# A change to a kernel

A Trainium2 kernel in raw Bass. Each change is traced through the code before it is run; then its result is given, and at the end why.

## The inputs

From the reference program:

~~~python
D_MODEL = 2048
BATCH = 1
SEQ = 256
DEPTH = 1
N_MIXERS = 2
N_META = 16
CONV_WIDTH = 31
HEAD_DIM = 64
N_HEADS = D_MODEL // HEAD_DIM
N_KV_HEADS = N_HEADS // 8
GROUP = N_HEADS // N_KV_HEADS
WINDOW = 128
BLOCK = 128
N_BUCKETS = 32
MAX_DISTANCE = 128
D_FF = ((8 * D_MODEL + 3 * 256 - 1) // (3 * 256)) * 256
QKV_WIDTH = (N_HEADS + 2 * N_KV_HEADS) * HEAD_DIM
RMS_EPS = 1e-6
LN_EPS = 1e-5
NEG_INF = -1e30
CHUNK = 64
FOX_HEADS = 8
FOX_HEAD_DIM = 128
FOX_WIDTH = FOX_HEADS * FOX_HEAD_DIM
Q_BLOCK = 128
FORGET_BIAS_INIT = 3.0
POOL_WINDOWS = (2, 4, 8, 16)
POOL_GROUPS = len(POOL_WINDOWS)
POOL_WIDTH = 1024
POOL_GROUP_DIM = POOL_WIDTH // POOL_GROUPS
N_BRANCHES = 2
IN_SPLITS = (
    FOX_WIDTH,
    2 * FOX_WIDTH,
    3 * FOX_WIDTH,
    3 * FOX_WIDTH + FOX_HEADS,
    3 * FOX_WIDTH + FOX_HEADS + POOL_WIDTH,
)
IN_COLS = 3 * FOX_WIDTH + FOX_HEADS + POOL_WIDTH + N_BRANCHES * D_MODEL
PEER_HEADS = 8
PEER_KEYS = 128
PEER_EXPERTS = PEER_KEYS * PEER_KEYS
def setup_inputs(seed=0):
    out = dict(first_inputs(seed))
    for name, value in second_inputs(seed + 1).items():
        if name != "x":
            out[name + "_2"] = value
    return out
def setup_inputs(seed=0):
    import zlib
    import numpy as np
    out = dict(_drawn_inputs(seed))
    spreads = {}
    factors = {'norm_ffn_post': 3.568,
     'norm1_g_2': 5.072,
     'q_norm_g_2': 8.0,
     'k_norm_g_2': 22.011,
     'pool_scale_2': 17.574,
     'norm2_g_2': 30.344}
    for name, (base, spread) in spreads.items():
        noise = np.random.default_rng([zlib.crc32(name.encode()), seed]).standard_normal(out[name].shape)
        drawn = base * np.exp(spread * noise) if base else spread * noise
        out[name] = jnp.asarray(drawn.astype(out[name].dtype))
    for name, factor in factors.items():
        out[name] = (out[name] * factor).astype(out[name].dtype)
    return out
~~~

## The kernel

This version passes the check below. Parts that the changes do not touch are left out, as marked.

~~~python
from contextlib import ExitStack, contextmanager
import numpy as np
import concourse.bass as bass
from concourse import mybir
D = 2048
T, META = 256, 16
TT = T // 128
KT = D // 128
L = META + T
FF = 5632
TAPS = 31
HEADS, HD = 8, 128
# ... lines 13 to 15 left out
PH, TOPK, NKEYS = 8, 16, 128
SLOTS = PH * TOPK
DENSE = 40
# ... lines 19 to 31 left out
COLUMNS = [("g_mix", KT), ("b_a", KT), ("b_g", KT), ("w_dw", KT * TAPS), ("b_dw", KT), ("ln_g", KT),
           ("ln_b", KT), ("g_q", 1), ("g_k", 1), ("pool_scale", 8)]
COL = {}
for _name, _n in COLUMNS:
# ... lines 36 to 43 stand in the diff
    out.update({f"full{b}": k for b, k in full.items()})
    out.update({f"empty{b}": k for b, k in empty.items()})
    if "used" in out:
        out["split"] = out["hi"] = out["used"]
        out["quad"] = out["used"] // 4
    return out
# ... lines 50 to 57 stand in the diff
    "ln": per_round(root=1, ln=7, silu=7, silu_hi=4, act=4, full=each((0, 1)), empty=each((0, 1))),
    "w_out": per_round(used=4, full={0: 1}, empty=each((0, 1))),
    "post": per_round(ssq=2, ms=2, root=2, rstd=1, xn=8, res=8, evac=8, full=each(BANKS8), empty=each(BANKS8)),
    "ffn": per_round(used=12, gate=4, hf=4, hhi=4, hlo=4, full={**each((0, 2, 4, 6), 2), **each((1, 3, 5))}, empty=each(BANKS8, 2)),
    "qk": per_round(used=4, full=each((0, 1, 2)), empty=each(range(4))),
    "forget": per_round(z_step=2, z_ln=1, logf=1, full=each((6, 7)), empty=each((6, 7))),
    "head_sums": per_round(qsq=4, root=1, rs=1, full={5: 1}, empty={5: 1}),
    "head_scales": per_round(full=each((6, 7), 4), empty=each((6, 7), 4)),
    "v": per_round(used=4, full={4: 1}, empty=each((4, 5))),
    "cum": per_round(lfb=1, full={6: 1}, empty={6: 1}),
    "score": per_round(full=each(range(4)), empty=each(range(4))),
# ... lines 69 to 84 left out
SHRINK = 2.0 ** -16
# ... lines 86 to 130 left out
    def after(self, key, k):
        base = self.base.get(key, 0)
        assert isinstance(base, int) or self.low.get(key, 0) + k > 0, (key, k)
        return base + k
# ... lines 135 to 154 left out
def two_layers(nc, stream, dense_u, taps, columns, x, meta, b_out, g_mix_post, g_ffn, g_ffn_post, g_norm1, g_norm2, w_forget,
# ... lines 156 to 158 left out
    K, Q = 1024, 32
    at = (nc.sbuf_base + 63) // 64 * 64
    names = set()
    def place(name, shape, offset, dt=f32):
        assert name not in names
        names.add(name)
        return nc.alloc_sbuf_tensor_at(name, shape, dt, offset=offset)
# ... lines 166 to 171 left out
    cols = keep("s_cols", [128, NCOLS])
    before_ident = at
    ident = keep("s_ident", [128, 128])
    before_ones = at
    ones = keep("s_ones", [128, 128])
# ... lines 177 to 182 left out
    stat = keep("s_stat", [128, 16])
# ... lines 184 to 190 left out
    at = (at + 511) // 512 * 512
    xres = keep("s_xres", [128, TT, D])
    ring0 = at
    raw = [keep(f"s_raw{i}", [128, 2048]) for i in range(4)]
    w_hi = [keep(f"s_w_hi{i}", [128, 2048], f32r) for i in range(2)]
    w_lo = [keep(f"s_w_lo{i}", [128, 2048], f32r) for i in range(2)]
    a_both = keep("s_a", [128, 2, KT, L], f32r)
    a_hi, a_lo = a_both[:, 0], a_both[:, 1]
# ... lines 199 to 205 stand in the diff
    cvg = place("s_cvg", [128, 4, CVG], S + 0)
    cacc = place("s_cacc", [128, 2, T], S + 4864)
    sig = place("s_sig", [128, 4, L], S + 6912)
    tap_blocks = [place(f"s_tap_blocks{i}", [128, 4, STEPS, Q], S + at_k * K) for i, at_k in enumerate((11, 75))]
    turned = [place(f"s_turned{i}", [128, 4, SPAN], S + 66 * K + i * 4544) for i in range(2)]
    shift = place("s_shift", [128, T], S + 15 * K)
    cvo = place("s_cvo", [128, KT, T], S + 16 * K)
    sq = place("s_sq", [128, KT, T], S + 32 * K)
    mean = place("s_mean", [128, T], S + 48 * K)
    rstd = place("s_rstd", [128, T], S + 49 * K)
# ... lines 216 to 258 left out
    NE = len(panel_early)
    score = place("s_score", [128, TT * PH, 2 * NKEYS], S + 16 * K)
    NU, NV, NW, NH, BATCH, LAG = 5, 7, 4, 4, 4, 4
# ... lines 262 to 317 left out
    put_by = nc.dram_tensor("put_by", (2, 128, D), f32, kind="Internal").ap()
    with ExitStack() as ctx:
        bank = [ctx.enter_context(nc.psum_tensor(f"bank{b}", [128, 512], f32)) for b in range(8)]
        def sem(name):
            return ctx.enter_context(nc.semaphore(name))
        raw_loaded = [sem(f"raw_loaded{i}") for i in range(4)]
        hi_ready = sem("hi_ready")
        split_ready = sem("split_ready")
        xs_late_ready = sem("xs_late_ready")
        panel_used = sem("panel_used")
        bank_full = [sem(f"bank_full{b}") for b in range(8)]
        bank_empty = [sem(f"bank_empty{b}") for b in range(8)]
        dve_passed = sem("dve_passed")
# ... lines 331 to 337 stand in the diff
        const_ready, stat_clear = sem("const_ready"), sem("stat_clear")
        evac_hi = sem("evac_hi")
        ssq_ready = sem("ssq_ready")
        ms_ready = sem("ms_ready")
        root_ready = sem("root_ready")
        rstd_ready = sem("rstd_ready")
        xs_ready = sem("xs_ready")
        meta_scaled = sem("meta_scaled")
        res_ready = sem("res_ready")
        conv_ready = sem("conv_ready")
        a_hi_ready, a_lo_ready = sem("a_hi_ready"), sem("a_lo_ready")
        taps_loaded = [sem(f"taps_loaded{i}") for i in range(2)]
        taps_used, tile_turned = sem("taps_used"), sem("tile_turned")
        sample_full, shift_ready, square_ready = sem("sample_full"), sem("shift_ready"), sem("square_ready")
# ... lines 352 to 384 left out
        def four_tiles(b):
            return bank[b][:, :].rearrange("p (a t) -> p a t", a=4)
        block = ctx.enter_context(nc.Block())
# ... lines 388 to 396 stand in the diff
            with sp.Fori(1, NPANELS // 4) as q:
                for s in range(4):
                    sp.wait_ge(panel_used, q * 4 + (s - 4 + 1 + 1))
                    sp.dma_start(raw[s][:, :], panels[bass.ds(q, 1), s].rearrange("a p n -> (a p) n"))\
                        .then_inc(raw_loaded[s], 16)
            for d in range(NE, 2 * DENSE):
                if d == DENSE:
                    sp.wait_ge(panel_used, NPANELS + 1 + DENSE)
                    sp.wait_ge(one_key_used, 4)
                    sp.dma_start(xn_late[:, :], put_by[0]).then_inc(xn_back, 16)
                    sp.wait_ge(one_key_used, 8)
                    sp.dma_start(xres_late[:, :], put_by[1]).then_inc(xres_back, 16)
                if DENSE <= d < DENSE + 2:
                    sp.wait_ge(one_key_used, 12 + 4 * (d - DENSE))
                if d < NE + 2:
                    sp.wait_ge(split_ready, NSPLITS - 3 + d - NE)
                else:
                    sp.wait_ge(panel_used, NPANELS + 1 + d + 1 - 2)
                src = dense_u[d] if d < DENSE else expert_v[(SPARSE + d - DENSE) * NKEYS:(SPARSE + d - DENSE + 1) * NKEYS, :]
                r = (d - NE) % 2
                sp.dma_start(raw[r][:, :], src).then_inc(raw_loaded[r], 16)
            for t in range(TT):
                for q in range(4):
                    sp.wait_ge(out_ready, 4 * t + q + 1)
# ... lines 421 to 423 left out
            sp.wait_ge(stored, 16 * 16 * TT)
        @block.gpsimd
        def _(pool):
            n = Counts()
            pool.memset(ident[:, :], 0.0).then_inc(pool_step, 1)
            pool.memset(ones[:, :], 1.0).then_inc(pool_step, 1)
# ... lines 430 to 440 left out
            for t in range(TT):
                pool.wait_ge(x_loaded[t], 16)
# ... lines 443 to 447 left out
                ins.then_inc(pool_step, 1)
                n.base["pool_step"] += 1
            def link(ins):
# ... lines 451 to 456 stand in the diff
                pool.dma_start(tap_blocks[k % 2][:, :, :, :].rearrange("p g m c -> p (g m c)"), taps[k]).then_inc(taps_loaded[k % 2], 16)
            pool.wait_ge(panel_used, 1 + 32 + 6)
            pool.dma_start(gffn_row[:, :], g_ffn_post.partition_broadcast(128)).then_inc(rows_loaded, 16)
# ... lines 460 to 462 left out
            for stage, times in (("norm0", 1), ("presplit", 1), ("w_in", 1), ("unsplit", 1), ("ln", 1), ("w_out", 4), ("post", 2), ("ffn", FF // 512)):
# ... lines 464 to 475 left out
            pool.wait_ge(bank_empty[3], n.after("empty3", 0))
            link(pool.memset(pin[:, :, 0:PADP], 0.0))
            for g, w in enumerate(POOL_WINDOWS):
                src, s = pin[:, 2 * g:2 * g + 2, :], 1
                own = src
                for k in range(g + 1):
                    dst = (win_a, win_b)[k % 2][:, :, :]
# ... lines 483 to 491 left out
                pool.tensor_tensor(some, some, own[:, :, PADP:], ALU.subtract).then_inc(mixed_ready, 1)
# ... lines 493 to 501 left out
            pool.dma_start(put_by[1], xres[:, 1, :]).then_inc(late_stored, 16)
# ... lines 503 to 551 left out
        def _(act):
            n = Counts()
            def col(name, k):
                return cols[:, COL[name] + k:COL[name] + k + 1]
            def split_hi(c):
                s = (c + 1) % 4
                act.wait_ge(raw_loaded[s], n.after("quad", (c + 1) // 4 + 1) * 16)
                act.wait_ge(panel_used, n.after("used", c))
                act.activation(w_hi[s % 2][:, :], raw[s][:, :], ACT.Copy).then_inc(hi_ready, 1)
            def chunk_squared(src, junk, t, c, first):
                part = slice(c * 512, (c + 1) * 512)
# ... lines 563 to 568 left out
            def root(k, width=TT):
                act.wait_ge(ms_ready, n.after("ms", k))
                act.activation(stat[:, 4:4 + width], stat[:, 4:4 + width], ACT.Sqrt).then_inc(root_ready, 1)
            def mean_root(k):
                act.wait_ge(ms_ready, n.after("ms", k))
                act.activation(stat[:, 4:4 + TT], stat[:, 0:TT], ACT.Sqrt, scale=1.0 / D, bias=stat[:, 8:9]).then_inc(root_ready, 1)
            def early_root():
                act.activation(stat[:, 10:11], stat[:, 10:11], ACT.Sqrt)
            def transposed_hi():
                for b in range(4):
                    for t in range(TT):
                        act.wait_ge(bank_full[4 * t + b], n.after(f"full{4 * t + b}", 1))
                        where = slice(t * 128, (t + 1) * 128)
                        act.activation(a_hi[:, 4 * b:4 * b + 4, where], four_tiles(4 * t + b), ACT.Copy).then_inc(evac_hi, 1)
            with n.rounds(act, "norm0"):
                act.wait_ge(stat_clear, 1)
                act.activation(stat[:, 7:8], stat[:, 7:8], ACT.Sqrt)
                def own_root(k, rows, c):
                    act.wait_ge(ssq_ready, n.after("ssq", k))
                    act.activation(stat[rows, 4 + c:5 + c], stat[rows, c:c + 1], ACT.Sqrt, scale=1.0 / D, bias=stat[rows, 8:9])\
                        .then_inc(root_ready, 1)
                act.wait_ge(meta_loaded, 16)
                act.activation(meta_junk[:, :], meta_sb[:, :], ACT.Square,
                               accum_out=stat[0:META, 2:3]).then_inc(ssq_ready, 1)
# ... lines 593 to 613 stand in the diff
                if k >= 2:
                    act.wait_ge(taps_used, k - 1)
                for x in range(8 * part, 8 * part + 8):
                    g, s = x // SHIFTS, x % SHIFTS
                    ins = act.activation(turned[k % 2][s * Q:(s + 1) * Q, g, :], cvg[g * Q:(g + 1) * Q, j, META + s:META + s + SPAN], ACT.Copy)
                if part or k == NTURNED - 1:
                    ins.then_inc(tile_turned, 1)
            def conv_squared(first, last):
                act.wait_ge(conv_ready, last)
                act.activation(sq[:, first:last, :], cvo[:, first:last, :], ACT.Square).then_inc(square_ready, 1)
            def first_split(c):
                s = (c + 1) % 4
                act.wait_ge(raw_loaded[s], 16)
                act.activation(w_hi[s % 2][:, :], raw[s][:, :], ACT.Copy).then_inc(hi_ready, 1)
# ... lines 628 to 639 stand in the diff
                first_split(2)
                for i in range(4):
                    for p in range(8):
                        if p % 2 == 0 and i + p:
                            gate_sigmoid(*divmod(4 * i + p // 2 - 1, 4))
                        if (i, p) == (1, 0):
                            act.wait_ge(sample_full, 1)
                            act.activation(shift[:, :], bank[2][:, 0:T], ACT.Copy, scale=1.0 / 256).then_inc(shift_ready, 1)
# ... lines 648 to 659 left out
                act.activation(cacc[:, 1, :], bank[5][:, 0:T], ACT.Copy, scale=1.0 / Q).then_inc(bank_empty[5], 1)
            def late_split(s):
                act.wait_ge(raw_loaded[s], n.after("quad", 1) * 16)
                act.activation(w_hi[s % 2][:, :], raw[s][:, :], ACT.Copy).then_inc(hi_ready, 1)
# ... lines 664 to 668 left out
            with n.rounds(act, "ln"):
                act.wait_ge(bank_empty[1], n.after("empty1", 1))
                act.activation(rstd[:, :], rstd[:, :], ACT.Sqrt, bias=stat[:, 9:10]).then_inc(root_ready, 1)
                for m in range(7):
# ... lines 673 to 677 left out
                    if m > 4:
                        act.wait_ge(silu_ready, n.after("silu", m + 1))
                        act.activation(a_hi[:, some, 0:T], sq[:, some, :], ACT.Copy).then_inc(silu_hi, 1)
                for g in range(2):
                    some = slice(4 * g, 4 * g + 4)
                    act.activation(a_hi[:, some, 0:T], sq[:, some, :], ACT.Copy).then_inc(silu_hi, 1)
# ... lines 684 to 696 left out
            rows_squared(3).then_inc(ssq_ready, 1)
            def post(base):
# ... lines 699 to 704 left out
                ins.then_inc(ssq_ready, 1)
# ... lines 706 to 709 left out
            def hidden_hi(blk):
                for f in range(2 * blk, 2 * blk + 2):
                    act.wait_ge(hf_ready, n.after("hf", f + 1))
                    act.activation(h_hi[:, f, :], hf[:, f, :], ACT.Copy).then_inc(hhi_ready, 1)
# ... lines 714 to 734 left out
            with n.rounds(act, "ffn"):
# ... lines 736 to 740 left out
                ins.then_inc(ssq_ready, 1)
            with n.rounds(act, "post"):
                post(12)
            def copies_out(i, dst, offset):
                for j in range(4):
                    if j < 3:
                        act.wait_ge(bank_full[j], n.after(f"full{j}", 1))
                    else:
                        act.wait_ge(panel_used, n.after("used", 4))
                    act.activation(dst[:, bass.ds(i * 4 + j, 1), offset:offset + T].rearrange("p a t -> p (a t)"),
                                   bank[j][:, 0:T], ACT.Copy).then_inc(bank_empty[j], 1)
            def heads_squared(i):
                act.wait_ge(bank_empty[3], n.after("empty3", 0))
                act.activation(qsq[:, 4 * i:4 * i + 4, :], qk[:, 4 * i:4 * i + 4, :], ACT.Square).then_inc(qsq_ready, 1)
# ... lines 755 to 763 left out
            def log_sigmoid():
                with n.rounds(act, "forget"):
                    act.wait_ge(bank_full[6], n.after("full6", 1))
                    act.activation(four_z[:, :], bank[6][:, 0:T], ACT.Copy).then_inc(bank_empty[6], 1)
                    split_hi(0)
                    split_hi(1)
                    act.wait_ge(bank_empty[7], n.after("empty7", 1))
                    act.activation(fg[:, 1, :], fg[:, 0, :], ACT.Abs).then_inc(z_step, 1)
                    act.wait_ge(z_step, n.after("z_step", 1))
                    act.activation(fg[:, 1, :], fg[:, 1, :], ACT.Exp, scale=-1.0).then_inc(z_step, 1)
                    act.wait_ge(z_step, n.after("z_step", 2))
                    act.activation(fg[:, 2, :], fg[:, 1, :], ACT.Ln, bias=1.0).then_inc(z_ln, 1)
# ... lines 776 to 790 left out
            for r in range(2):
                with n.rounds(act, "v"):
                    for c in range(4):
                        split_hi(c)
                    for t in range(TT):
                        if t == 0:
                            act.wait_ge(bank_full[4], n.after("full4", 1))
                        else:
                            act.wait_ge(panel_used, n.after("used", 4))
# ... lines 800 to 802 left out
            def exponentials():
                with n.rounds(act, "softmax"):
                    act.wait_ge(negmax_ready, n.after("negmax", 1))
                    for h in range(HEADS):
                        act.activation(lg0[:, h, :], lg0[:, h, :], ACT.Exp, bias=negmax[:, h:h + 1],
                                       accum_out=den[:, h:h + 1])
                        ins = act.activation(lg1[:, h, :], lg1[:, h, :], ACT.Exp, bias=negmax[:, HEADS + h:HEADS + h + 1],
                                             accum_out=den[:, HEADS + h:HEADS + h + 1])
# ... lines 811 to 901 left out
            def score_banks(two):
                with n.rounds(act, "keys_6" if two % 2 else "keys_4"):
                    for t in range(TT):
                        b = 4 + (2 * two + t) % 4
                        act.wait_ge(bank_full[b], n.after(f"full{b}", 1))
                        rows = score_row(t * PH + 2 * two)
# ... lines 908 to 942 left out
            def one_spread(g, q, s):
                own = slice(q * Q, (q + 1) * Q)
                return act.activation(spread[g % NW][s * Q:(s + 1) * Q, q, :], shifted[own, :], ACT.Copy,
                                      scale=hid[g % NH][own, s:s + 1])
# ... lines 947 to 955 left out
            def gelu_of(g, some):
                act.activation(gelu[g % NH][:, some], adot[g % NH][:, some], ACT.Gelu_apprx_tanh, scale=1.0 / SHRINK).then_inc(gelu_ready, 1)
# ... lines 958 to 974 left out
            def slots_transposed(t):
                act.wait_ge(bank_full[6 + t], slots_full[t])
                act.activation(slots_t[t][:, :], bank[6 + t][:, 0:3 * SLOTS], ACT.Copy).then_inc(bank_empty[6 + t], 1)
# ... lines 978 to 988 left out
            def one_keys(f):
# ... lines 990 to 993 left out
                four = key_four(f)
                for e in range(4):
                    token = (4 * f + e) % 128
                    ins = act.activation(four[:, e * NKEYS:(e + 1) * NKEYS], iota_f[:, :], ACT.Abs, scale=-1.0,
                                         bias=slots_t[t][:, SLOTS + token:SLOTS + token + 1])
                ins.then_inc(distance_ready, 1)
                act.wait_ge(distance_ready, f + 1)
                act.activation(four, four, ACT.Relu, scale=-1.0, bias=1.0).then_inc(one_key_ready, 1)
# ... lines 1002 to 1037 left out
        def _(dve):
            n = Counts()
            def col(name, k):
                return cols[:, COL[name] + k:COL[name] + k + 1]
# ... lines 1042 to 1046 left out
            def link(ins):
                step(ins)
                settled()
# ... lines 1050 to 1054 left out
            def mean_square(k, width=TT):
                dve.wait_ge(ssq_ready, n.after("ssq", k))
                dve.tensor_scalar(stat[:, 4:4 + width], stat[:, 0:width], 1.0 / D, RMS_EPS, ALU.mult, ALU.add)\
                    .then_inc(ms_ready, 1)
            def inverse(k, width=TT):
                dve.wait_ge(root_ready, n.after("root", k))
                dve.reciprocal(stat[:, 4:4 + width], stat[:, 4:4 + width]).then_inc(rstd_ready, 1)
            def mean_sum(k, first):
                dve.wait_ge(ssq_ready, n.after("ssq", k))
                dve.tensor_reduce(stat[:, 0:TT], parts[:, first:first + 8].rearrange("p (t c) -> p t c", t=TT), AX.X, ALU.add)\
                    .then_inc(ms_ready, 1)
            def transposed_lo(b):
                for t in range(TT):
                    dve.wait_ge(evac_hi, n.after("evac", 2 * b + t + 1))
                    where = slice(t * 128, (t + 1) * 128)
                    four = slice(4 * b, 4 * b + 4), where
                    dve.tensor_tensor(a_lo[:, *four], four_tiles(4 * t + b), a_hi[:, *four].bitcast(f32), ALU.subtract)\
                        .then_inc(bank_empty[4 * t + b], 1)
            dve.memset(stat[:, 8:9], RMS_EPS)
            dve.memset(stat[:, 9:10], LN_EPS)
            dve.memset(stat[:, 10:11], 1.0)
            dve.memset(stat[:, 0:8], 1.0).then_inc(stat_clear, 1)
            dve.wait_ge(const_ready, 3)
            link(dve.tensor_copy(inv_count[:, :], inv_count_i[:, :]))
            dve.reciprocal(inv_count[:, :], inv_count[:, :]).then_inc(counts_ready, 1)
            with n.rounds(dve, "norm0"):
                def own_inverse(k, rows, c):
# ... lines 1082 to 1117 stand in the diff
                    dve.wait_ge(bank_empty[2 * j], n.after(f"empty{2 * j}", i + 1))
                for tap in range(first, end):
                    w = feature("w_dw", i, j, TAPS, tap)
                    u = cvg[:, j, META + tap:META + tap + T]
                    acc = cacc[:, tap % 2, :]
                    if tap == 0:
                        step(dve.tensor_scalar(acc, u, w, feature("b_dw", i, j), ALU.mult, ALU.add))
                        continue
                    if tap == 1:
                        step(dve.scalar_tensor_tensor(acc, u, w, shift[:, :], ALU.mult, ALU.subtract) if i else
# ... lines 1128 to 1135 left out
            def turned_out(k):
                i, j = TURNED_TILES[k]
                dve.wait_ge(taps_used, k + 1)
                if k:
                    dve.scalar_tensor_tensor(cvo[:, 4 * i + j, :], bank[2 * j][:, 0:T], feature("b_dw", i, j), shift[:, :],
                                             ALU.add, ALU.subtract).then_inc(conv_ready, 1)
                else:
                    dve.tensor_scalar(cvo[:, 4 * i + j, :], bank[2 * j][:, 0:T], feature("b_dw", i, j), None, ALU.add).then_inc(conv_ready, 1)
# ... lines 1144 to 1190 left out
            def silu_lo(m):
                some = slice(4 * ((m + 2) % 4), 4 * ((m + 2) % 4) + 4)
                dve.wait_ge(silu_hi, n.after("silu_hi", m + 1))
                dve.tensor_tensor(a_lo[:, some, 0:T], sq[:, some, :], a_hi[:, some, 0:T].bitcast(f32), ALU.subtract).then_inc(act_ready, 1)
            with n.rounds(dve, "ln"):
                dve.wait_ge(bank_full[0], n.after("full0", 1))
                dve.tensor_scalar(mean[:, :], bank[0][:, 0:T], 1.0 / D, None, ALU.mult).then_inc(bank_empty[0], 1)
                dve.wait_ge(bank_empty[0], n.after("empty0", 1))
# ... lines 1199 to 1203 left out
                dve.wait_ge(root_ready, n.after("root", 1))
# ... lines 1205 to 1220 left out
            for i in range(4):
                with n.rounds(dve, "w_out"):
# ... lines 1223 to 1225 left out
                    for t in range(TT):
                        if t == 0:
                            dve.wait_ge(bank_full[0], n.after("full0", 1))
                        else:
                            dve.wait_ge(panel_used, n.after("used", 4))
                        part = slice(i * 512, (i + 1) * 512)
                        dve.tensor_tensor(yrow[:, t, part], bank[t][:, :], bout_row[:, part], ALU.add).then_inc(bank_empty[t], 1)
# ... lines 1233 to 1235 left out
            def normed_chunk(dst, row, c):
                part = slice(c * 512, (c + 1) * 512)
# ... lines 1238 to 1240 left out
            def post(row, pre_row):
                def gains(t, c):
                    part = slice(c * 512, (c + 1) * 512)
# ... lines 1244 to 1248 left out
                dve.wait_ge(root_ready, n.after("root", 1))
# ... lines 1250 to 1254 left out
                for c in range(4):
                    part = slice(c * 512, (c + 1) * 512)
# ... lines 1257 to 1263 left out
                dve.wait_ge(rstd_ready, n.after("rstd", 1))
# ... lines 1265 to 1273 left out
            def ffn(first, last=False):
                def halves_added(dst, b, used, k):
                    if b % 2:
                        dve.wait_ge(panel_used, n.after("used", used))
# ... lines 1278 to 1306 left out
                for b in range(8):
# ... lines 1308 to 1312 left out
                    dst = yrow[:, t, c * 512:(c + 1) * 512]
# ... lines 1314 to 1506 left out
            for i in range(4):
                with n.rounds(dve, "w_out_2"):
# ... lines 1509 to 1511 left out
                    for t in range(TT):
# ... lines 1513 to 1516 left out
                        dst = xres[:, t, i * 512:(i + 1) * 512]
# ... lines 1518 to 1542 left out
            def best_keys(th, half):
                keys_of = slice(half * NKEYS, (half + 1) * NKEYS)
                part = slice(half * TOPK, (half + 1) * TOPK)
# ... lines 1546 to 1581 left out
            def dot(k):
# ... lines 1583 to 1588 left out
                for h in range(2):
                    half = slice(h * D // 2, (h + 1) * D // 2)
                    ins = dve.tensor_tensor_reduce(out=u_slot[r][:, half], in0=u_slot[r][:, half],
                                                   in1=xn_late[:, half] if t else xn[:, 0, half],
                                                   scale=SHRINK, scalar=0.0, op0=ALU.mult, op1=ALU.add,
                                                   accum_out=halfdot[g % NH][:, h * BATCH + s:h * BATCH + s + 1])
# ... lines 1595 to 1602 left out
            def one_keys_2(m):
# ... lines 1604 to 1608 left out
                columns = [slots_t[m // 16][:, kind * SLOTS + first:kind * SLOTS + first + 8].unsqueeze(2).to_broadcast([128, 8, DENSE])
# ... lines 1610 to 1612 left out
                dve.tensor_tensor(eight, eight, columns[1], ALU.mult).then_inc(one_key_2_ready, 1)
# ... lines 1614 to 1701 left out
        def _(pe):
            n = Counts()
            def into(b, k):
                wait(pe, bank_empty[b], n.after(f"empty{b}", k))
# ... lines 1706 to 1725 left out
            def feature_major(banks, tokens, c0, panels, kper, k, only=None, ready=None, between=None, double=False):
                width = len(banks) * 128
                for c in only or range(panels):
                    s = panel(c0 + c)
                    for j, b in enumerate(banks):
                        for kk in range(kper):
# ... lines 1732 to 1736 left out
                            if ready and j == 0 and kt % 4 == 0:
                                pe.wait_ge(bank_empty[4 + kt // 4], ready[kt // 4])
# ... lines 1739 to 1746 left out
            def token_major(banks, only=range(4), ready=None):
                for c in only:
                    s = panel(c)
                    for t, b in enumerate(banks):
                        for kk in range(4):
# ... lines 1752 to 1757 left out
                            ins = product(bank[b][:, :], (a_hi[:, kt, tile], a_lo[:, kt, tile]),
                                          (w_hi[s][:, where], w_lo[s][:, where]), kt == 0, kt == KT - 1)
# ... lines 1760 to 1763 left out
            def tokens(k):
                return a_hi[:, k, 0:T], a_lo[:, k, 0:T]
            def both_tokens(k):
# ... lines 1767 to 1785 stand in the diff
                i, j = TURNED_TILES[k]
                pe.wait_ge(bank_empty[2 * j], n.after(f"empty{2 * j}", i + 1))
                pe.wait_ge(taps_loaded[k % 2], 16 * (k // 2 + 1))
                pe.wait_ge(tile_turned, k + 1 + (k == NTURNED - 1))
                for m in range(STEPS):
# ... lines 1791 to 1794 left out
            def group_sum(b, src, k, g, start, stop):
                return pe.matmul(bank[b][g * Q:(g + 1) * Q, 0:T], ones[:, 0:Q], src[:, k, :], start=start, stop=stop)
            n.past("presplit")
            with n.rounds(pe, "w_in"):
                for i in range(4):
                    for p in range(8):
# ... lines 1801 to 1805 left out
                        into(p, i)
                        if c < 2:
                            pe.wait_ge(raw_loaded[c], 16)
                        else:
                            s = panel(c)
# ... lines 1811 to 1816 stand in the diff
                            else:
                                ins = product(bank[p][:, 0:L], (w_hi[s][:, where], w_lo[s][:, where]), (a_hi[:, k, :], a_lo[:, k, :]),
                                              start, stop)
# ... lines 1820 to 1845 left out
            with n.rounds(pe, "ln"):
# ... lines 1847 to 1852 left out
                pe.wait_ge(conv_ready, KT - 1)
# ... lines 1854 to 1856 left out
                pe.wait_ge(conv_ready, KT)
                pe.matmul(bank[0][:, 0:T], ones[:, :], cvo[:, KT - 1, :], start=False, stop=True).then_inc(bank_full[0], 1)
                pe.wait_ge(square_ready, 7)
                pe.matmul(bank[1][:, 0:T], ones[:, :], sq[:, KT - 1, :], start=False, stop=True).then_inc(bank_full[1], 1)
# ... lines 1861 to 1873 left out
            with n.rounds(pe, "w_out"):
                plain_panels()
                token_major((0, 1), only=(2, 3), ready=lambda c, kk: kk or pe.wait_ge(act_ready, c - 1))
            with n.rounds(pe, "w_out", 3):
                token_major((0, 1), ready=lambda c, kk: kk or c > 1 or pe.wait_ge(act_ready, c + 3))
# ... lines 1879 to 1904 left out
            ready = [n.after(f"empty{b}", 0) for b in range(4, 8)]
# ... lines 1906 to 1911 left out
            ready = [n.after(f"empty{b}", 0) for b in range(4, 8)]
# ... lines 1913 to 2059 left out
            ready = [n.after(f"empty{b}", 0) for b in range(4, 8)]
# ... lines 2061 to 2080 left out
            def residual(t):
                for q in range(4):
                    for c in range(4):
                        part = slice(c * 512, (c + 1) * 512)
# ... lines 2085 to 2087 left out
            def dense_u_panel(d):
# ... lines 2089 to 2096 left out
                source = panel_early[d] if d < NE else raw[(d - NE) % 2]
# ... lines 2098 to 2117 left out
            def token_four(f):
# ... lines 2119 to 2123 left out
                four = key_four(f)
# ... lines 2125 to 2193 left out
    first = w_in.reshape(-1, 128, 2048)
# ... lines 2195 to 2243 left out
~~~

## The check

Each version is built for the chip and then run in the instruction-level simulator with its race detector on. The run must end, and the outputs must be finite and agree with the reference within bounds. A version can fail by a data race, a semaphore race, a deadlock, NaN or inf, wrong values, a read of memory that it has not written, or a refusal by the build. The simulator fills memory that was never written with NaN and refuses most reads of bytes that still belong to an earlier tile. The race detector takes semaphore waits and drains, with what follows from them, as order. Queue order serves between TensorE's matmuls and transposes, except in the row-tile case below; on another engine it does not order a compute instruction's write after an earlier compute instruction's read, whatever the distance. It also counts as data races, when nothing orders them, two engines on one PSUM bank and 32-partition quadrant, reads included; two matmuls from different row tiles of one tiling mode into one bank and quadrant; and two Pool instructions in which different Q7 cores both read or both write the same 16 partitions, the cores being counted from each operand's start partition. A wait on an engine's compute instruction covers its earlier compute instructions. Most reads of SBUF or PSUM bytes last written under another tensor's name are refused, padding included.

## Change 1, to the kernel above

~~~diff
--- before.py
+++ after.py
@@ -36,8 +36,6 @@
     COL[_name] = sum(n for _, n in COLUMNS[:len(COL)])
 NCOLS = sum(n for _, n in COLUMNS)
 BANKS8 = range(8)
-ACT_BANKS = ((0, 0), (0, 2), (1, 1))
-DVE_BANKS = ((0, 1), (0, 3), (1, 0), (1, 2), (1, 3))
 def per_round(**signals):
     full, empty = signals.pop("full", {}), signals.pop("empty", {})
     out = dict(signals)
@@ -50,8 +48,7 @@
 def each(banks, k=1):
     return {b: k for b in banks}
 PER_ROUND = {
-    "norm0": dict(per_round(ssq=3, root=3, rstd=3, xs=4, xs_late=4, full=each(BANKS8),
-                            empty={**each(BANKS8), 7: 2}), used=1),
+    "norm0": dict(per_round(ssq=3, root=3, rstd=3, full=each(BANKS8), empty={**each(BANKS8), 3: 2, 7: 2}), used=1),
     "presplit": per_round(split=-1, hi=-1),
     "w_in": per_round(used=32, conv=16, full=each((3, 5)), empty={**each(BANKS8, 4), 3: 5, 5: 5}),
     "unsplit": per_round(split=-2, hi=-2),
@@ -199,7 +196,10 @@
     S = at
     a_f = place("s_a_f", [128, KT, L], S + 32 * K)
     xs = place("s_xs", [128, TT, D], S + 16 * K)
-    xs0 = place("s_xs0", [128, TT, D], S + 0)
+    scaled_f = place("s_scaled_f", [128, KT, L], S + 0)
+    x_junk = place("s_x_junk", [128, D], S + 24 * K)
+    rows_of = place("s_rows_of", [128, TT, 128], S + 75 * K)
+    meta_rows_of = place("s_meta_rows_of", [META, META], S + 76 * K)
     meta_sb = place("s_meta", [META, D], S + 16 * K)
     meta_junk = place("s_meta_junk", [META, D], S + 66 * K)
     CVG = TAPS - 1 + L + 2
@@ -331,7 +331,9 @@
         dve_step = sem("dve_step")
         pool_step = sem("pool_step")
         x_loaded = [sem(f"x_loaded{t}") for t in range(TT)]
-        meta_loaded, cols_loaded = sem("meta_loaded"), sem("cols_loaded")
+        meta_loaded, cols_loaded, gain_loaded = sem("meta_loaded"), sem("cols_loaded"), sem("gain_loaded")
+        rows_of_ready, factors_full = sem("rows_of_ready"), sem("factors_full")
+        scaled_ready, gate_scaled, first_scaled = sem("scaled_ready"), sem("gate_scaled"), sem("first_scaled")
         rows_loaded, small_loaded, late_loaded = sem("rows_loaded"), sem("small_loaded"), sem("late_loaded")
         gpre_loaded, gnorm1_loaded = sem("gpre_loaded"), sem("gnorm1_loaded")
         row_squared = sem("row_squared")
@@ -388,9 +390,10 @@
         @block.sync
         def _(sp):
             sp.dma_start(meta_sb[:, :], meta).then_inc(meta_loaded, 16)
-            for t in range(TT):
-                sp.dma_start(xres[:, t, :], x[t * 128:(t + 1) * 128, :]).then_inc(x_loaded[t], 16)
-            sp.dma_start(cols[:, :], columns).then_inc(cols_loaded, 16)
+            sp.dma_start(xres[:, 0, :], x[0:128, :]).then_inc(x_loaded[0], 16)
+            sp.dma_start(cols[:, 0:KT], columns[:, 0:KT]).then_inc(gain_loaded, 16)
+            sp.dma_start(xres[:, 1, :], x[128:256, :]).then_inc(x_loaded[1], 16)
+            sp.dma_start(cols[:, KT:], columns[:, KT:]).then_inc(cols_loaded, 16)
             for s in range(4):
                 sp.dma_start(raw[s][:, :], stream[s]).then_inc(raw_loaded[s], 16)
             panels = stream.rearrange("(q s) p n -> q s p n", s=4)
@@ -451,6 +454,7 @@
                 step(ins)
                 pool.wait_ge(pool_step, n.base["pool_step"])
             pool.wait_ge(panel_used, 1 + 2)
+            pool.wait_ge(a_lo_ready, 4)
             for k in range(NTURNED):
                 if k >= 2:
                     pool.wait_ge(taps_used, k - 1)
@@ -593,21 +597,19 @@
                 own_root(1, slice(0, META), 2)
                 for t in range(TT):
                     act.wait_ge(x_loaded[t], 16)
-                    act.activation(xs0[:, t, :], xres[:, t, :], ACT.Square, accum_out=stat[:, t:t + 1]).then_inc(ssq_ready, 1)
+                    act.activation(x_junk[:, :], xres[:, t, :], ACT.Square, accum_out=stat[:, t:t + 1]).then_inc(ssq_ready, 1)
                     own_root(2 + t, slice(0, 128), t)
                 act.wait_ge(cols_loaded, 16)
-                for t, b in ACT_BANKS:
-                    act.wait_ge(bank_full[4 * t + b], n.after(f"full{4 * t + b}", 1))
-                    for q in range(4):
-                        k = 4 * b + q
-                        ins = act.activation(a_f[:, k, META + t * 128:META + (t + 1) * 128],
-                                             bank[4 * t + b][:, q * 128:(q + 1) * 128], ACT.Copy, scale=col("g_mix", k))
-                    ins.then_inc(bank_empty[4 * t + b], 1)
             def gate_sigmoid(i, j):
                 act.wait_ge(panel_used, n.after("used", 8 * i + 2 * j + 2))
                 if i:
                     act.wait_ge(bank_empty[2 * j], n.after(f"empty{2 * j}", i))
-                act.activation(sig[:, j, :], bank[2 * j + 1][:, 0:L], ACT.Sigmoid, bias=col("b_g", 4 * i + j)).then_inc(bank_empty[2 * j + 1], 1)
+                if (i, j) == (0, 1):
+                    act.wait_ge(bank_empty[0], n.after("empty0", 1))
+                if i + j == 0:
+                    act.wait_ge(gate_scaled, 1)
+                source = bank[2 * j + 1][:, 0:L] if i + j else sig[:, 0, :]
+                act.activation(sig[:, j, :], source, ACT.Sigmoid, bias=col("b_g", 4 * i + j)).then_inc(bank_empty[2 * j + 1], 1)
             def tile_shifts(k, part):
                 i, j = TURNED_TILES[k]
                 act.wait_ge(bank_empty[2 * j], n.after(f"empty{2 * j}", i + 1))
@@ -628,12 +630,9 @@
             shifts_in = {(i, p): (2 * i + (0 if p > 1 else -1), p % 2) for i in range(4) for p in (0, 1, 4, 5) if i or p > 1}
             shifts_in.update({(3, 6): (7, 0), (3, 7): (7, 1)})
             for g in range(4):
-                for b in (g, 4 + g):
-                    act.wait_ge(bank_empty[b], n.after(f"empty{b}", 0))
-                if g == 0:
-                    act.wait_ge(bank_empty[7], n.after("empty7", -1))
+                act.wait_ge(scaled_ready, g + 1)
                 four = slice(4 * g, 4 * g + 4)
-                act.activation(a_hi[:, four, :], a_f[:, four, :], ACT.Copy).then_inc(a_hi_ready, 1)
+                act.activation(a_hi[:, four, :], scaled_f[:, four, :], ACT.Copy).then_inc(a_hi_ready, 1)
             n.past("presplit")
             with n.rounds(act, "w_in"):
                 first_split(1)
@@ -1082,36 +1081,53 @@
                     dve.wait_ge(root_ready, n.after("root", k))
                     dve.reciprocal(stat[rows, 4 + c:5 + c], stat[rows, 4 + c:5 + c]).then_inc(rstd_ready, 1)
                     dve.wait_ge(rstd_ready, n.after("rstd", k))
-                own_inverse(1, slice(0, META), 2)
-                dve.tensor_scalar(meta_sb[:, :], meta_sb[:, :], stat[0:META, 6:7], None, ALU.mult).then_inc(meta_scaled, 1)
-                for t, ready in ((0, xs_ready), (1, xs_late_ready)):
-                    own_inverse(2 + t, slice(0, 128), t)
-                    for c in range(4):
-                        part = slice(c * 512, (c + 1) * 512)
-                        dve.tensor_scalar(xs0[:, t, part], xres[:, t, part], stat[:, 4 + t:5 + t], None, ALU.mult).then_inc(ready, 1)
-                dve.wait_ge(cols_loaded, 16)
+                def rows_spread(dst, rows, c):
+                    dve.tensor_scalar(dst, ident[rows, rows], stat[rows, 4 + c:5 + c], None, ALU.mult).then_inc(rows_of_ready, 1)
+                def with_gain(t, b):
+                    dve.wait_ge(bank_full[4 * t + b], n.after(f"full{4 * t + b}", 1))
+                    gains = cols[:, COL["g_mix"] + 4 * b:COL["g_mix"] + 4 * b + 4].unsqueeze(2).to_broadcast([128, 4, 128])
+                    dve.tensor_tensor(a_f[:, 4 * b:4 * b + 4, META + t * 128:META + (t + 1) * 128], four_tiles(4 * t + b), gains,
+                                      ALU.mult).then_inc(bank_empty[4 * t + b], 1)
+                dve.wait_ge(gain_loaded, 16)
                 dve.wait_ge(panel_used, n.after("used", 1))
                 gains = cols[:, COL["g_mix"]:COL["g_mix"] + KT].unsqueeze(2).to_broadcast([128, KT, META])
                 dve.tensor_tensor(a_f[:, :, 0:META], bank[7][:, 0:KT * META].rearrange("p (k m) -> p k m", k=KT), gains,
                                   ALU.mult).then_inc(bank_empty[7], 1)
-                for t, b in DVE_BANKS:
-                    dve.wait_ge(bank_full[4 * t + b], n.after(f"full{4 * t + b}", 1))
-                    gains = cols[:, COL["g_mix"] + 4 * b:COL["g_mix"] + 4 * b + 4].unsqueeze(2).to_broadcast([128, 4, 128])
-                    dve.tensor_tensor(a_f[:, 4 * b:4 * b + 4, META + t * 128:META + (t + 1) * 128], four_tiles(4 * t + b), gains,
-                                      ALU.mult).then_inc(bank_empty[4 * t + b], 1)
-                dve.memset(cvg[:, :, TAPS - 1 + L:], 0.0)
-                link(dve.memset(cvg[:, :, 0:TAPS - 1], 0.0))
+                own_inverse(1, slice(0, META), 2)
+                rows_spread(meta_rows_of[:, :], slice(0, META), 2)
+                for t in range(TT):
+                    for b in range(3):
+                        with_gain(t, b)
+                    own_inverse(2 + t, slice(0, 128), t)
+                    rows_spread(rows_of[:, t, :], slice(0, 128), t)
+                    with_gain(t, 3)
+                dve.wait_ge(factors_full, 1)
+                for b in range(8):
+                    dve.wait_ge(bank_empty[b], n.after(f"empty{b}", 2 if b == 7 else 1))
+                factors = bank[3][:, 0:L]
+                for g in range(4):
+                    four = slice(4 * g, 4 * g + 4)
+                    dve.tensor_tensor(scaled_f[:, four, :], a_f[:, four, :], factors.unsqueeze(1).to_broadcast([128, 4, L]),
+                                      ALU.mult).then_inc(scaled_ready, 1)
                 for g in range(4):
                     four = slice(4 * g, 4 * g + 4)
                     dve.wait_ge(a_hi_ready, g + 1)
-                    dve.tensor_tensor(a_lo[:, four, :], a_f[:, four, :], a_hi[:, four, :].bitcast(f32), ALU.subtract).then_inc(a_lo_ready, 1)
+                    dve.tensor_tensor(a_lo[:, four, :], scaled_f[:, four, :], a_hi[:, four, :].bitcast(f32), ALU.subtract).then_inc(a_lo_ready, 1)
+                dve.wait_ge(a_lo_ready, 4)
+                dve.wait_ge(cols_loaded, 16)
+                dve.memset(cvg[:, :, TAPS - 1 + L:], 0.0)
+                link(dve.memset(cvg[:, :, 0:TAPS - 1], 0.0))
             def feature(name, i, j, per=1, k=0):
                 first = COL[name] + (4 * i + j) * per + k
                 return cols[:, first:first + 1]
             def glu(i, j):
                 dve.wait_ge(panel_used, n.after("used", 8 * i + 2 * j + 2))
+                if i + j == 0:
+                    dve.tensor_tensor(sig[:, 0, :], bank[1][:, 0:L], factors, ALU.mult).then_inc(gate_scaled, 1)
+                    dve.tensor_tensor(sig[:, 1, :], bank[0][:, 0:L], factors, ALU.mult).then_inc(bank_empty[3], 1)
+                    dve.wait_ge(bank_empty[3], n.after("empty3", 0))
                 dve.wait_ge(bank_empty[2 * j + 1], n.after(f"empty{2 * j + 1}", i + 1))
-                dve.scalar_tensor_tensor(cvg[:, j, TAPS - 1:TAPS - 1 + L], bank[2 * j][:, 0:L], feature("b_a", i, j), sig[:, j, :],
+                dve.scalar_tensor_tensor(cvg[:, j, TAPS - 1:TAPS - 1 + L], bank[2 * j][:, 0:L] if i + j else sig[:, 1, :], feature("b_a", i, j), sig[:, j, :],
                                          ALU.add, ALU.mult).then_inc(bank_empty[2 * j], 1)
             def conv(i, j, first, end):
                 if first == 0:
@@ -1767,19 +1783,29 @@
                 return a_both[:, :, k, 0:T]
             pe.wait_ge(const_ready, 3)
             with n.rounds(pe, "norm0"):
-                pe.wait_ge(meta_scaled, 1)
+                pe.wait_ge(meta_loaded, 16)
                 for k in range(KT):
                     ins = pe.transpose(bank[7][:, k * META:(k + 1) * META], meta_sb[:, k * 128:(k + 1) * 128], ident[0:META, 0:META])
                 ins.then_inc(panel_used, 1)
-                for t, ready in ((0, xs_ready), (1, xs_late_ready)):
+                for t in range(TT):
+                    pe.wait_ge(x_loaded[t], 16)
                     for b in range(4):
-                        pe.wait_ge(ready, b + 1)
                         if 4 * t + b == 7:
                             into(7, 1)
                         for q in range(4):
                             k = 4 * b + q
-                            ins = pe.transpose(bank[4 * t + b][:, q * 128:(q + 1) * 128], xs0[:, t, k * 128:(k + 1) * 128], ident[:, :])
+                            ins = pe.transpose(bank[4 * t + b][:, q * 128:(q + 1) * 128], xres[:, t, k * 128:(k + 1) * 128], ident[:, :])
                         ins.then_inc(bank_full[4 * t + b], 1)
+                for b in (0, 1, 2, 4, 5, 6):
+                    into(b, 1)
+                into(3, 1)
+                into(7, 2)
+            def factors_spread():
+                pe.wait_ge(rows_of_ready, 3)
+                pe.matmul(bank[3][:, 0:META], ones[0:META, :], meta_rows_of[:, :], start=True, stop=True)
+                for t in range(TT):
+                    ins = pe.matmul(bank[3][:, META + t * 128:META + (t + 1) * 128], ones[:, :], rows_of[:, t, :], start=True, stop=True)
+                ins.then_inc(factors_full, 1)
             for b in range(8):
                 into(b, 0)
             def conv_tile(k):
@@ -1811,6 +1837,8 @@
                             if c == 2:
                                 pe.wait_ge(a_lo_ready, 4)
                         for k in range(KT):
+                            if (c, k) == (0, 3):
+                                factors_spread()
                             where, start, stop = slice(k * 128, (k + 1) * 128), k == 0, k == KT - 1
                             if c < 2:
                                 ins = pe.matmul(bank[p][:, 0:L], raw[c][:, where], a_f[:, k, :], start=start, stop=stop)
~~~

### Trace

1. The diff, hunk by hunk.
   - Constants: `ACT_BANKS` and `DVE_BANKS` go. `PER_ROUND["norm0"]` drops xs and xs_late, and its empty counts become 1 per bank with 3: 2 and 7: 2.
   - Buffers: `xs0` goes. `scaled_f` (S+0), `x_junk` (S+24K), `rows_of` (S+75K) and `meta_rows_of` (S+76K) come.
   - Semaphores: gain_loaded, rows_of_ready, factors_full, scaled_ready, gate_scaled and first_scaled are added.
   - SP: the columns load is split in two, and x[0] goes ahead of the gains.
   - Pool: a wait `a_lo_ready, 4` comes before the tap loads.
   - ACT: the squares write x_junk, the evacuations go, `gate_sigmoid` changes for i + j == 0, and the split reads scaled_f.
   - DVE: norm0 evacuates all eight banks, spreads the factors and scales. `glu(0, 0)` scales banks 0 and 1 by `factors`.
   - PE: transposes read raw meta_sb and xres. `into` waits are added at the end of norm0, and `factors_spread` is called at (c, k) == (0, 3).

2. Space and overlays. scaled_f is 16*272*4 = 17408 bytes, S+0 to S+17K. It overlaps meta_sb (S+16K to S+24K) by 1 KiB. Do readers of meta_sb end first? The PE transposes end in panel_used 1, which DVE waits for. The ACT Square of meta ends in ssq 1, then root 1, which `own_inverse(1, ...)` waits for. Both precede the scaled_f write on DVE. x_junk fills S+24K to S+32K and a_f begins at S+32K, so the two meet without overlap.

3. Later owners of those bytes. cvg at S+0 is written after `dve.wait_ge(a_lo_ready, 4)`, and DVE's a_lo step had waited for `a_hi_ready` 1 to 4, so ACT's reads of scaled_f are over. tap_blocks[0] at S+11K and tap_blocks[1] at S+75K are loaded by Pool after `panel_used` 3 and `a_lo_ready` 4. rows_of is read by PE in the middle of c = 0, ahead of panel_used 2. Those closings hold, given that the signals arrive.

4. First writers of moved reads. ident and ones are covered for PE by `const_ready, 3`, and for DVE by its own earlier wait on the same semaphore. xres[t] reaches PE through `x_loaded[t], 16`, and meta_sb through `meta_loaded, 16`. The gain columns reach DVE through `gain_loaded, 16`. The rest of cols reaches DVE and ACT through `cols_loaded, 16`. Each read has a writer under its own name.

5. norm0 by hand for the banks. PE transposes meta into bank 7, panel_used = 1. DVE evacuates it, bank_empty[7] = 1. For t = 0, banks 0 to 3 fill, and `with_gain(0, b)` raises bank_empty[0..3] to 1. For t = 1, banks 4 to 6 fill, and bank 7 fills after `into(7, 1)`. `with_gain(1, b)` brings bank_empty[4..6] to 1 and bank_empty[7] to 2. PE's added waits ask for 1 on banks 0 to 6 and 2 on bank 7, and all are met. At this moment bank_empty[3] is 1.

6. Does the table agree? norm0 now declares empty3 = 2. The second increment has to be found. The only added one is in `glu(0, 0)`: `dve.tensor_tensor(sig[:, 1, :], bank[0][:, 0:L], factors, ALU.mult).then_inc(bank_empty[3], 1)`. It stands after `dve.wait_ge(panel_used, n.after("used", 8 * i + 2 * j + 2))`. In w_in the used base is 1, so that wait is panel_used >= 3.

7. What follows norm0 on PE? The unchanged lines stand outside the `with`:
   `for b in range(8):` / `into(b, 0)`.
   `into` is `wait(pe, bank_empty[b], n.after(f"empty{b}", k))`, and `after` returns base + k. Is the base already advanced here? The removed ACT lines used `n.after("empty7", -1)` after norm0 to name bank 7's meta evacuation, with empty7 = 2, so the base is 2 outside the block. The same holds for bank 3 now. For b = 0, 1, 2 the loop waits for 1, which is met. For b = 3 it waits for bank_empty[3] >= 2.

8. Can the second increment arrive? DVE in `glu(0, 0)` needs panel_used >= 3. The meta transposes gave 1, and the next two come from panels c = 0 and c = 1, which PE issues inside `with n.rounds(pe, "w_in")`, after the loop. PE is in order and stands at the loop. PE waits for DVE's increment, and DVE waits for PE's panels.

9. Could DVE even reach `glu`? `dve.wait_ge(factors_full, 1)` stands in norm0. factors_full comes from `factors_spread()`, called at c = 0, k = 3 in w_in, also after the loop. So DVE already stops there, with ACT held on `scaled_ready` 1 and Pool on panel_used 3. Nothing else printed increments bank_empty[3] before w_in. Before the change bank 3's base was 1 and the loop passed. The body of `wait` is left out, but a helper given semaphore and value 2 has no earlier PE wait on bank 3 at 2 to stand for it.

10. Other places. In `factors_spread`, three single matmuls with start=True write disjoint columns of bank 3. The Trainium skill's PSUM page says start clears only the has_written bits, and none of the three accumulates, so the earlier columns stay. The open group in bank 0 is untouched.

11. `glu(0, 0)` operands: `bank[1][:, 0:L]` and `factors = bank[3][:, 0:L]` are both PSUM tensors of one VectorE tensor_tensor. The Trainium skill's PSUM page states that a VectorE instruction may take at most one PSUM tensor input, and that the second reads as zeros with no error. This would spoil the first gate tile, or be refused if the builder checks it. No printed line shows such a check.

12. Weighing. The cycle is certain on every schedule: PE at `into(3, 0)` for 2, DVE at `factors_full` for 1. It is met before the double PSUM read can execute. The double PSUM read would come first only as a build refusal, which is possible but unsupported. The forecast is a deadlock right after the norm0 transposes.

Verdict before the run: it deadlocks (chance of passing: 3 in 100).

### Result

The version was refused by the build.

~~~text
AssertionError: tensor_tensor: in0 and in1 cannot both be in PSUM; an instruction reads at most one non-scalar input from PSUM (copy one to SBUF first)
  line 2269, in kernel: two_layers(nc, *args)
  line 1036, in two_layers: @block.vector
  line 1174, in _: glu(*divmod(4 * i + p // 2 - 1, 4))
  line 1126, in glu: dve.tensor_tensor(sig[:, 0, :], bank[1][:, 0:L], factors, ALU.mult).then_inc(gate_scaled, 1)
~~~

## Trying a fix

Step 11 found it: in `glu(0, 0)`, the message's line 1126 reads `bank[1]` and `factors` from PSUM. The next product repeats this with `bank[0]`. Steps 7 to 9 found the deadlock behind it: `into(3, 0)` needs 2 before w_in can produce it.

~~~diff
--- before.py
+++ after.py
@@ -1124,6 +1124,8 @@
                 dve.wait_ge(panel_used, n.after("used", 8 * i + 2 * j + 2))
                 if i + j == 0:
-                    dve.tensor_tensor(sig[:, 0, :], bank[1][:, 0:L], factors, ALU.mult).then_inc(gate_scaled, 1)
-                    dve.tensor_tensor(sig[:, 1, :], bank[0][:, 0:L], factors, ALU.mult).then_inc(bank_empty[3], 1)
+                    dve.tensor_copy(sig[:, 2, :], factors).then_inc(first_scaled, 1)
+                    dve.wait_ge(first_scaled, 1)
+                    dve.tensor_tensor(sig[:, 0, :], bank[1][:, 0:L], sig[:, 2, :], ALU.mult).then_inc(gate_scaled, 1)
+                    dve.tensor_tensor(sig[:, 1, :], bank[0][:, 0:L], sig[:, 2, :], ALU.mult).then_inc(bank_empty[3], 1)
                     dve.wait_ge(bank_empty[3], n.after("empty3", 0))
                 dve.wait_ge(bank_empty[2 * j + 1], n.after(f"empty{2 * j + 1}", i + 1))
@@ -1808,5 +1810,6 @@
                 ins.then_inc(factors_full, 1)
             for b in range(8):
-                into(b, 0)
+                if b != 3:
+                    into(b, 0)
             def conv_tile(k):
                 i, j = TURNED_TILES[k]
~~~

Each product now has one PSUM input. `sig[:, 2, :]` is free until `gate_sigmoid(0, 2)`, which follows ACT's wait on `bank_empty[0]`, and `first_scaled` orders copy before use. PE already waited for bank 3 at 1; `into(p, i)` still asks for 2 before panel 3 overwrites the factors. Panels 0 and 1 can now release DVE. Left-out lines, the inserted matmuls and rounding against the bounds remain the risks. Chance of passing: 77 in 100.

The patched version passed the check.

The patched version passed, so the build accepts one PSUM input per product and the run ends; it was not run on a chip. The patch cures the fault for the check and keeps the change's plan, at the price of one copy into `sig[:, 2, :]` and a wait on `first_scaled`. The skipped `into(3, 0)` was not tested alone, so the deadlock rests on reading. No further place shows in the printed lines.

## Why change 1 failed

The rule is the PSUM page's: a VectorE instruction takes at most one tensor input from PSUM, and the message shows that the builder asserts it for `tensor_tensor`. Before the change the DVE evacuations of norm0 multiplied a bank by `gains`, which lie in SBUF, and no tensor of factors stood in PSUM. The four `scaled_f` products are also within the rule, since `a_f` is in SBUF.

On a chip. The build refuses this version, so no program exists and nothing reaches a chip.

The trace in hindsight. Step 11 found the deciding fact, the operands and the rule, but quoted only one of the two offending products. Step 12 then went wrong: it called a refusal "possible but unsupported" and ranked the cycle first. It assumed that a builder check must be printed to count. The section "The check" lists "a refusal by the build" as a failure, and the build comes before any run, so the broken operand rule, which can be read off one instruction while the kernel is built, should have ranked first. Not every engine rule is checked at the build, but the message shows that this one is.

The cycle of steps 7 to 9 holds by reading, with the body of `wait` left out, but no run met it. Before the change the evacuation of bank 3 in norm0 gave the one increment that its base asked for. The change sets that base to 2 and leaves the second increment to `glu(0, 0)`, while `factors_full` also comes only after the loop. The patched version skips bank 3 there and leaves the wait for 2 to `into(p, i)` at p = 3 in w_in, after the two panels that release DVE. The counts in steps 2 and 5 recount correctly.

To carry over. When a change adds a VectorE instruction, or makes a name stand for a PSUM slice, list the memory of each tensor input of every VectorE instruction concerned. Rank two PSUM tensor inputs as a build refusal ahead of any deadlock, because the build comes first.
